# A change to a kernel

A Trainium2 kernel in raw Bass. Each change is traced through the code before it is run; then its result is given, and at the end why.

## The inputs

From the reference program:

~~~python
D_MODEL = 1024
BATCH = 1
SEQ = 256
DEPTH = 2
GRID_W = 64
CTX_LEN = 256
EPS = 1e-6
ROPE_BASE = 10000.0
ATTN_BLOCK = 128
A_HEADS = 4
A_DK = 128
A_DV = 128
A_WIDTH = A_HEADS * A_DK
HGRN_CHUNK = 16
B_HEADS = 4
B_HALF = 64
B_DV = 2 * B_HALF
B_WIDTH = B_HEADS * B_DV
EVEN_IN = 5 * A_WIDTH + 3 * B_WIDTH
C_HEADS = 16
C_KV_HEADS = 4
C_HEAD_DIM = 64
C_WINDOW = 128
ODD_IN = (C_HEADS + 2 * C_KV_HEADS) * C_HEAD_DIM
N_EXPERTS = 16
N_GROUPS = 4
EXPERTS_PER_GROUP = N_EXPERTS // N_GROUPS
TOP_K = 2
D_EXPERT = 1024
MOE_BLOCK = 128
N_EVEN = (DEPTH + 1) // 2
N_ODD = DEPTH // 2
F32 = jnp.float32
DEPTH_2 = 1
F_GROUP_W = 128
F_WIDTH = D_MODEL // 2
F_GROUPS = F_WIDTH // F_GROUP_W
D_INNER = (3 * D_MODEL) // 2
SSD_HEAD_DIM = 64
SSD_HEADS = D_INNER // SSD_HEAD_DIM
SSD_GROUPS = 4
D_STATE = 128
CONV_W = 3
CHUNK = 128
CONV_CH = D_INNER + 2 * SSD_GROUPS * D_STATE
N_BRANCH = 2
P_IN = F_WIDTH + D_INNER + CONV_CH + 2 * SSD_HEADS + N_BRANCH * D_MODEL
EC_FACTOR = 2
def setup_inputs(seed=0):
    out = dict(first_inputs(seed))
    for name, value in second_inputs(seed + 1).items():
        if name != "x":
            out[name + "_2"] = value
    return out
def setup_inputs(seed=0):
    import zlib
    import numpy as np
    out = dict(_drawn_inputs(seed))
    spreads = {}
    factors = {'hgrn_lb_logits': 3.872,
     'hgrn_onorm_g': 3.215,
     'swa_sink': 8.0,
     'norm_ffn_post_2': 4.029,
     'd_skip_2': 2.953}
    for name, (base, spread) in spreads.items():
        noise = np.random.default_rng([zlib.crc32(name.encode()), seed]).standard_normal(out[name].shape)
        drawn = base * np.exp(spread * noise) if base else spread * noise
        out[name] = __import__('jax').numpy.asarray(drawn.astype(out[name].dtype))
    for name, factor in factors.items():
        out[name] = (out[name] * factor).astype(out[name].dtype)
    return out
~~~

## The kernel

This version passes the check below. Parts that the changes do not touch are left out, as marked.

~~~python
import math
import numpy as np
import concourse.bass as bass
from concourse import mybir
P = 128
D = 1024
NS = 5
SLOT = 8 * 512
F32 = mybir.dt.float32
U32 = mybir.dt.uint32
I32 = mybir.dt.int32
F32R = mybir.dt.float32r
# ... lines 13 to 17 left out
XROWS = 23 * P
C_ID, C_LE, C_LT, C_GE, C_COS, C_SIN, C_ROT, C_NF, C_NB = 0, 128, 256, 384, 512, 768, 1024, 1152, 1280
C_IOTA, C_ONE, C_EX, C_GW, C_REP, C_SUM = 1408, 1440, 1441, 1457, 1461, 1473
C_KEEP = 1489
# ... lines 22 to 76 left out
        self.sem, self.base, self.step = sem, base, step
    def __call__(self, n):
        return self.sem, self.base + self.step * (n + 1)
class Signals:
    def __init__(self, nc):
        self.nc, self.idle, self.made = nc, {}, 0
    def new(self, name, by, step=1):
        idle = self.idle.setdefault(by, [])
        if idle:
            sem, base = idle.pop(0)
        else:
            self.made += 1
            sem, base = self.nc.alloc_semaphore(f"{name}_{self.made}"), 0
        sig = Sig(sem, base, step)
        sig.by = by
        return sig
    def retire(self, total, *sigs):
        for s in sigs:
            self.idle[s.by].append((s.sem, s.base + s.step * total))
class Steps:
    def __init__(self, eng, sem):
        self.eng, self.sem, self.n = eng, sem, 0
    def add(self, ins):
        ins.then_inc(self.sem, 1)
        self.n += 1
    @property
    def now(self):
        return self.sem, self.n
    def settle(self, ins):
        self.add(ins)
        self.eng.wait_ge(self.sem, self.n)
class Pieces:
    def __init__(self):
        self.rows, self.at = [], {}
        self.slot, self.use, self.prev, self.order, self.count = [], [], [], [], {"pe": 0, "dve": 0}
    def add(self, key, src, by, k=8, width=512):
        self.at[key] = len(self.rows)
# ... lines 114 to 135 left out
def program(nc, I, out):
    pe, dve, act, pool, sp = nc.tensor, nc.vector, nc.scalar, nc.gpsimd, nc.sync
    S = Signals(nc)
    vs = Steps(dve, nc.alloc_semaphore("vector_step"))
    gs = Steps(pool, nc.alloc_semaphore("gpsimd_step"))
    met = {e: Steps(e, nc.alloc_semaphore(f"{n}_met")) for e, n in ((pe, "tensor"), (dve, "vector"), (act, "scalar"))}
    def meet(eng):
        mine = met[eng]
        mine.add(eng.drain())
        for e, s in met.items():
            if e is not eng:
                eng.wait_ge(s.sem, mine.n)
# ... lines 148 to 152 left out
    def tile(name, words, at, dt=F32, parts=P):
        placed[0] += 1
        return nc.alloc_sbuf_tensor_at(f"{name}_{placed[0]}", [parts, words], dt, offset=low + 4 * at)[:, :]
    top = [0]
# ... lines 157 to 160 left out
    ring_t = fixed("ring", NS * SLOT)
    X0 = top[0]
    X = fixed("X", 4 * D).rearrange("p (c d) -> p c d", c=4)
    MOD = fixed("MOD", D, parts=12)
    KC = fixed("KC", C_KEEP + 7)[:, 0:C_KEEP]
    ones = fixed("ones", P)
    CT = fixed("CT", 32)
    CP0 = top[0]
# ... lines 169 to 174 stand in the diff
    A0 = top[0]
    ROOM = 22360
    ident = KC[:, C_ID:C_ID + P]
    PS = nc.alloc_psum_tensor("PS", [P, 4096], F32)[:, :]
    def bank(i, n=1):
        return PS[:, i * 512:(i + n) * 512]
    def room(name, words, at, dt=F32, parts=P):
        assert at + words <= ROOM, (name, at + words)
        return tile(name, words, A0 + at, dt, parts)
    def chunked(a, c):
        return a.rearrange("p (c n) -> p c n", c=c)
# ... lines 186 to 189 left out
    def ready_table(func):
        n = readied[0]
        readied[0] += 1
        act.activation(column(1856 + n, 1), ones[:, 0:1], func)
    XP = nc.dram_tensor("XP", [XROWS, D], F32).ap()
    YP = nc.dram_tensor("YP", [XROWS, D], F32).ap()
    M0 = nc.dram_tensor("M0", [12, D], F32).ap()
    M1 = nc.dram_tensor("M1", [12, D], F32).ap()
    M2 = nc.dram_tensor("M2", [12, D], F32).ap()
    HD = nc.dram_tensor("HD", [P, 8 * 512], F32).ap()
    def mm(o, l, r, start, stop, **kw):
        return pe.matmul(o, l, r, start=start, stop=stop, **kw)
    W = Pieces()
# ... lines 203 to 205 left out
    moe = {"g": I["moe_w_gate"], "u": I["moe_w_up"], "d": I["moe_w_down"]}
# ... lines 207 to 210 left out
    PAIRS = (("g", 0), ("g", 1), ("u", 0), ("u", 1), ("d", 0), ("d", 1))
# ... lines 212 to 239 left out
    end1 = len(W.rows)
# ... lines 241 to 261 left out
                for h in range(2):
                    for e in (e0, e0 + 1):
                        W.add((2, e, m, h), cols(last_experts[m][0, e], 0, k0=512 * h, k=4, width=D), "pe", k=4, width=D)
    end2 = len(W.rows)
# ... lines 266 to 271 stand in the diff
    cut_high = S.new("cut_high", "act")
    cut_low = S.new("cut_low", "dve")
    unit_done = S.new("unit_done", "pe")
    wide_slots = {}
    def piece(key):
        n = W.at[key]
        s, (_, _, k, width) = W.slot[n], W.rows[n]
        a = ring_t[:, s * SLOT:(s + 1) * SLOT] if s < NS else wide_slots[s]
        return chunked(a[:, 0:k * width], k), n
# ... lines 281 to 285 left out
    def landed(n):
        return landed_sems[W.slot[n]], 16 * (W.use[n] + 1)
    def consumed(n):
        return used(W.order[n])
# ... lines 290 to 307 left out
    def sync_pieces(start, end):
        for n in range(start, end):
            src, by, k, width = W.rows[n]
            before = W.prev[n]
            if before is not None and W.rows[before][1] == "pe":
                sp.wait_ge(*consumed(before))
            elif before is not None:
                sp.wait_ge(*cut_low(last_unit[before]))
            dst, _ = piece(next_key[n])
            sp.dma_start(dst, src).then_inc(landed(n)[0], 16)
    next_key = {n: key for key, n in W.at.items()}
    class Cut:
# ... lines 320 to 323 left out
        def weights(self, i):
            if self.source:
                return self.source(i)
            return piece_unit(*units[self.first + i])
        def through(self, i):
            return self.done(self.first + i)
        def scalar(self, i):
            if i >= self.n:
                return
            w, there = self.weights(i)
            act.wait_ge(*there)
            if i >= len(self.bufs):
                act.wait_ge(*self.done(self.first + i - len(self.bufs)))
            act.copy(self.bufs[i % len(self.bufs)][0], w).then_inc(self.high.sem, 1)
        def vector(self, i):
            if i >= self.n:
                return
            w, _ = self.weights(i)
            high, low = self.bufs[i % len(self.bufs)]
            dve.wait_ge(*self.high(self.first + i))
            dve.tensor_tensor(low, w, high.bitcast(F32), ALU.subtract).then_inc(self.low.sem, 1)
        def tensor_T(self, i, outs, parts, q):
# ... lines 346 to 355 left out
            last.then_inc(self.done.sem, 1)
# ... lines 357 to 376 left out
    def two(a):
        return a.rearrange("p (c t) -> p c t", c=2)
    def of_chunk(parts, c):
        return tuple((lambda k, a=a: a[:, k, c * P:(c + 1) * P]) for a in parts)
    def normed(chunks, shift, scale, U, HT, rs, squares, there=(), mod_there=()):
# ... lines 382 to 475 left out
    def small(n):
        small_top[0] += n
        return column(small_top[0] - n, n)
    def to_row(src):
        return src.rearrange("(a b) -> a b", a=1)
    def to_all(src, n):
        return to_row(src).to_broadcast([P, n])
# ... lines 483 to 485 left out
    MODS = []
# ... lines 487 to 501 left out
    mod_out = S.new("mod_out", "act_q", 16)
# ... lines 503 to 507 left out
    def mod_gpsimd(u):
        _, _, bias, gains, _, _, h = MODS[u]
        _, GB, br = mod_tiles(u)
        sl = slice(512 * h, 512 * h + 512)
# ... lines 512 to 519 left out
        for row, g in gains:
            for r in range(2):
                pool.dma_start(GB[row + r:row + r + 1, :], to_row(g)[:, sl]).then_inc(loaded.sem, 16)
    def mod_tensor(u):
        tag, half, _, _, _, js, h = MODS[u]
        sums, _, br = mod_tiles(u)
# ... lines 526 to 547 left out
    def mod_vector(u):
        tag, _, _, _, dst, js, h = MODS[u]
        sums, GB, _ = mod_tiles(u)
        for _ in js:
# ... lines 552 to 559 left out
    def mod_scalar(u):
        _, _, _, _, dst, js, h = MODS[u]
        _, GB, _ = mod_tiles(u)
        for _ in js:
# ... lines 564 to 568 left out
        for _ in g:
# ... lines 570 to 622 left out
    H = chunked(room("H", 4 * D, 0), 4)
# ... lines 624 to 662 left out
        sl = slice(2 * q, 2 * q + 2)
        act.copy(HP[0][:, sl, :], HT[:, sl, :]).then_inc(part_high.sem, 1)
    def part_vector(HT, HP, q):
        sl = slice(2 * q, 2 * q + 2)
# ... lines 667 to 768 left out
    for eng in (pe, act, dve):
# ... lines 770 to 796 left out
        e2, _, ee, kk, qq, _, _, _ = hgrn_tiles[d]
# ... lines 798 to 801 left out
        _, lt, _, _, _, A_, tA, Sf = hgrn_tiles[d]
# ... lines 803 to 827 left out
        for step, c in enumerate(chunk_order(d)):
# ... lines 829 to 858 left out
                    ins.then_inc(R["weighed"].sem, 1)
# ... lines 860 to 891 left out
        _, lt, _, _, _, A_, tA, Sf = hgrn_tiles[d]
# ... lines 893 to 906 left out
        for step, c in enumerate(chunk_order(d)):
# ... lines 908 to 942 left out
        _, lt, _, _, _, A_, tA, Sf = hgrn_tiles[d]
# ... lines 944 to 951 left out
        for step, c in enumerate(chunk_order(d)):
# ... lines 953 to 1006 left out
    def mods(one, us, at=None):
# ... lines 1008 to 1026 left out
    in_turns(hgrn_tensor(0), hgrn_tensor(1), mods(mod_tensor, range(2, 6), at=BESIDE_LEVELS))
    in_turns(hgrn_vector(0), hgrn_vector(1), mods(mod_vector, range(2, 6), at=BESIDE_LEVELS))
    in_turns(hgrn_scalar(0), hgrn_scalar(1), mods(mod_scalar, range(2, 6), at=BESIDE_LEVELS))
    for eng in (pe, act, dve):
# ... lines 1031 to 1080 left out
    for eng in (pe, act, dve):
# ... lines 1082 to 1100 left out
    NZ = XROWS // P
# ... lines 1102 to 1172 left out
        sl = slice(2 * q, 2 * q + 2)
# ... lines 1174 to 1200 left out
    for eng in (pe, act, dve):
# ... lines 1202 to 1326 left out
    for eng in (pe, act, dve):
# ... lines 1328 to 1336 left out
    gate_spread, gate_taken = S.new("gate_spread", "pe"), S.new("gate_taken", "dve")
    added, gained = S.new("added", "dve"), S.new("gained", "dve")
    x_squared = S.new("x_squared", "act")
    cutW = Cut(wo_units, 8, cut_bufs)
    def wo_tensor():
# ... lines 1342 to 1347 left out
        for r in range(2):
# ... lines 1349 to 1352 left out
            last.then_inc(gate_spread.sem, 1)
        for h in range(2):
            if h:
                pe.wait_ge(*gate_taken(1))
            for q in range(4):
                cutW.tensor(4 * h + q, [bank(4 * h + c) for c in allc], [of_chunk(YP_, c) for c in allc], q, q == 0, q == 3)
    def wo_scalar():
        for t in range(8):
            c, j = t // 2, 4 * (t % 2)
            act.wait_ge(*y_turned(t))
            act.copy(YP_[0][:, j:j + 4, c * P:(c + 1) * P], chunked(bank(t), 4)).then_inc(y_high.sem, 1)
        for i in range(8):
            cutW.scalar(i)
        for c in allc:
            act.wait_ge(*gained(4 + c))
            if c:
                act.wait_ge(*x_squared(c - 1))
            act.activation(SQ, X[:, c, :], ACT.Square, accum_out=XS[:, c:c + 1]).then_inc(x_squared.sem, 1)
    def wo_vector():
        for t in range(8):
# ... lines 1373 to 1375 left out
            dve.tensor_tensor(YP_[1][:, j:j + 4, sl], chunked(bank(t), 4), YP_[0][:, j:j + 4, sl].bitcast(F32),
                              ALU.subtract).then_inc(y_low.sem, 1)
        cutW.vector(0)
        cutW.vector(1)
        for r in range(2):
            dve.wait_ge(*gate_spread(r))
            dve.tensor_copy(gate_rows[r], bank(4 + 2 * r, 2)).then_inc(gate_taken.sem, 1)
        for h in range(2):
# ... lines 1384 to 1387 left out
            dve.wait_ge(*gate_taken(1))
            dve.wait_ge(*x_back(1))
            for c in allc:
                k = 4 * h + c
                if k > 1:
                    dve.wait_ge(*gained(k - 2))
                dve.tensor_tensor(branch[c % 2], bank(k), gate_rows[c // 2][:, sl], ALU.mult).then_inc(added.sem, 1)
                dve.wait_ge(*added(k))
                dve.tensor_tensor(X[:, c, sl], X[:, c, sl], branch[c % 2], ALU.add).then_inc(gained.sem, 1)
# ... lines 1397 to 1399 left out
    for eng in (pe, act, dve):
# ... lines 1401 to 1406 left out
    NOVER = 7
    def routed(layer, chunks, BL, zeroed, resume):
        wide = BL == P
        nch = len(chunks)
        N, Gn = 16 * nch, 4 * nch
        start = met[pe].n
        H = chunked(room("H", nch * D, 0), nch)
        HT = chunked(room("HT", nch * D, nch * D), 8)
        small_top[0] = 0
        rb, rw = small(16), small(256)
        rw3 = chunked(rw, 8)
        parts = room("logit_parts", nch * P, 2 * nch * D)
        v3 = lambda a: a.rearrange("p (c e) -> p c e", e=16)
        g4 = lambda a: a.rearrange("p (g e) -> p g e", e=4)
        c4 = lambda a: a.rearrange("p (c g) -> p c g", g=4)
        aff, sel, o1, o2, t1, t2, pos, blk, tt = (small(N) for _ in range(9))
        M = small(N + 16)
# ... lines 1424 to 1429 stand in the diff
        chance, row_turned, row_made = S.new("chances", "act"), S.new("row_turned", "pe"), S.new("row_made", "act")
        chosen, placed_ = S.new("chosen", "dve"), S.new("placed", "dve")
        sent = S.new("sent", "pool_q", 16)
        norm = normed(chunks, 6, 8, H, HT, XS, None)
        def route_gpsimd():
            after_meeting(pool, start)
            pool.memset(rw, 0.0).then_inc(rw_set.sem, 1)
            pool.wait_ge(*rw_set(0))
            pool.dma_start(rw3[:, :, 0:16], I["router_w"].rearrange("(c p) e -> p c e", p=P)).then_inc(rw_in.sem, 16)
# ... lines 1439 to 1448 stand in the diff
                        out=XP[:, :], out_offset=bass.IndirectOffsetOnAxis(ap=DST[:, k * nch + i:k * nch + i + 1], axis=0),
# ... lines 1450 to 1455 stand in the diff
            for k in range(8):
                q = k % 4
                last = mm(bank(0)[32 * q:32 * q + 32, 0:nch * P], rw3[:, k, :], HT[:, k, 0:nch * P], k < 4, k > 3, skip_group_check=True)
            last.then_inc(parts_made.sem, 1)
            for t in range(2 * nch):
                c, g = divmod(t, 2)
                if t == nch // 2:
                    route_sums()
                if t > 5:
                    pe.wait_ge(*row_made(t - 6))
# ... lines 1466 to 1471 stand in the diff
            for j in range(1, nch + 1):
                last = mm(b[:, 16 * j:N + 16], ones, M[:, 0:N + 16 - 16 * j], False, j == nch)
            last.then_inc(counted.sem, 1)
        def route_sums():
# ... lines 1476 to 1479 left out
        def route_scalar():
            def rows(ts):
                for t in ts:
                    c, g = divmod(t, 2)
                    act.wait_ge(*row_turned(t))
                    act.copy(H[:, c, 512 * g:512 * g + 512], bank(2 + t % 6)).then_inc(row_made.sem, 1)
            ready_table(ACT.Sigmoid)
            act.wait_ge(*logits(0))
            act.activation(aff, bank(1)[:, 0:N], ACT.Sigmoid).then_inc(chance.sem, 1)
            rows(range(2 * nch))
        def first_of_max(dst, val, weights, view, k):
# ... lines 1491 to 1494 left out
            vs.settle(dve.tensor_tensor(view(dst), view(dst), red.unsqueeze(2).to_broadcast([P, nch, k]), ALU.is_equal))
        def route_vector():
            for s in norm.ready:
                dve.wait_ge(*s)
            dve.wait_ge(*parts_made(0))
# ... lines 1500 to 1505 stand in the diff
            s4 = g4(sel)
            h2, l2 = hi.rearrange("p (g e) -> p g e", e=2), lo.rearrange("p (g e) -> p g e", e=2)
            vs.settle(dve.tensor_tensor(h2, s4[:, :, 0:2], s4[:, :, 2:4], ALU.max))
# ... lines 1509 to 1514 left out
            first_of_max(gt, gs_, KC[:, C_GW:C_GW + 4], c4, 4)
            vs.settle(dve.tensor_scalar(gt, gt, 1.0, 2 * BIG, ALU.subtract, ALU.mult))
            vs.settle(dve.tensor_tensor(g4(t1), g4(sel), gt.unsqueeze(2).to_broadcast([P, Gn, 4]), ALU.add))
            first_of_max(o1, t1, ew, v3, 16)
# ... lines 1519 to 1524 stand in the diff
            vs.settle(dve.tensor_tensor(den, wk[0], wk[1], ALU.add))
            vs.settle(dve.reciprocal(den, den))
            for k in range(2):
# ... lines 1528 to 1534 stand in the diff
            vs.settle(dve.tensor_tensor_scan(inc, ones[:, 0:16], exc, 0.0, ALU.mult, ALU.add))
            vs.settle(dve.tensor_tensor(exc, inc, exc, ALU.subtract))
            vs.settle(dve.tensor_scalar(blk, pos, float(BL), None, ALU.is_ge))
            for q in (2.0 * BL, 3.0 * BL):
                vs.settle(dve.scalar_tensor_tensor(out=blk, in0=pos, scalar=q, in1=blk, op0=ALU.is_ge, op1=ALU.add))
# ... lines 1540 to 1547 left out
            for k, o in enumerate((o1, o2)):
                vs.settle(dve.tensor_tensor(t2, o, t1, ALU.mult))
                vs.settle(dve.tensor_reduce(rowf[:, k * nch:(k + 1) * nch], v3(t2), AX.X, ALU.add))
            dve.tensor_copy(DST[:, 0:2 * nch], rowf).then_inc(placed_.sem, 1)
            for j in range(NOVER):
                vs.settle(dve.tensor_scalar(t2[:, 0:16], inc, float(j), None, ALU.is_le))
# ... lines 1554 to 1560 stand in the diff
        norm.vector()
        route_tensor()
        route_scalar()
# ... lines 1564 to 1570 stand in the diff
        by8 = lambda a: chunked(a, 8)
        if wide:
            xeT = [[by8(room("xeT", 1024, 2048 * i + 1024 * j, F32R)) for j in range(2)] for i in range(2)]
            hidT = [by8(room("hidT", 1024, 4096 + 1024 * j, F32R)) for j in range(2)]
            bufs = [[room("cut", 1024, 6144 + 2048 * i + 1024 * j, F32R) for j in range(2)] for i in range(4)]
            xe = [room("xe", D, 14336 + D * i) for i in range(2)]
            hid = [room("hid", D, 16384 + D * i) for i in range(2)]
            yo = [room("yo", D, 18432 + D * i) for i in range(2)]
        else:
            xeT = [by8(room("xeT", 512, 512 * i)) for i in range(2)]
            hidT = [by8(room("hidT", 512, 1024 + 512 * i)) for i in range(2)]
            xe = [room("xe", D, 2048 + D * i) for i in range(2)]
            hid = [room("hid", 512, 4096 + 512 * i) for i in range(2)]
            yo = [room("yo", 512, 5120), tile("yo", 512, CP0)]
        order = (("g", 0), ("g", 1), ("u", 0), ("u", 1), ("d", 0), ("d", 1))
        class Blocks:
# ... lines 1587 to 1608 left out
            def __getitem__(self, at):
                m, mt, h = at
# ... lines 1611 to 1616 left out
            def unit(self, i):
                m, j = divmod(i, 24)
                w, there, _ = self[m, "gud"[j // 8], j // 4 % 2]
# ... lines 1620 to 1636 left out
        def wide_turn_scalar(B, t, dst, j):
            act.wait_ge(*B.turned(t))
            act.copy(dst[0][:, j:j + 4, :], chunked(bank(6 + t % 2), 4)).then_inc(B.high.sem, 1)
        def wide_turn_vector(B, t, dst, j):
            dve.wait_ge(*B.high(t))
            dve.tensor_tensor(dst[1][:, j:j + 4, :], chunked(bank(6 + t % 2), 4), dst[0][:, j:j + 4, :].bitcast(F32),
                              ALU.subtract).then_inc(B.low.sem, 1)
# ... lines 1644 to 1653 left out
        def wide_hid_tensor(B, m):
            for h in range(2):
                pe.wait_ge(*B.hidden(2 * m + h))
# ... lines 1657 to 1663 left out
        def wide_product(B, m, mt, ks=range(8)):
# ... lines 1665 to 1672 left out
        def wide_cuts_scalar(B, m, mt, ks=range(8), end=24 * 16):
# ... lines 1674 to 1676 left out
        def wide_cuts_vector(B, m, mt, ks=range(8), end=24 * 16):
# ... lines 1678 to 1800 left out
        def narrow_pair(B, m, mt, T, b):
            for part in range(2):
                w, there, _ = B[m, mt, part]
# ... lines 1804 to 1889 left out
        for eng in (pe, act, dve):
            meet(eng)
        for eng in (pool, sp):
            after_meeting(eng, met[pe].n)
        many = nc.values_load(OE[0:1, 8:9], min_val=0, max_val=NOVER)
# ... lines 1895 to 1941 left out
        for eng in (pe, act, dve):
# ... lines 1943 to 1953 left out
        fg = room("final_g", D, 8192)
        groups = sorted({c // 2 for c in chunks})
        row_in = [S.new(f"row_in_{i}", "pool_q", 16) for i in range(nch)]
        mod_in2 = S.new("mod_next", "pool_q", 16)
        fg_in = S.new("final_in", "pool_q", 16) if layer else None
        gate_spread, scaled = S.new("gate_spread", "pe"), S.new("scaled", "act")
        gained, x_squared = S.new("gained", "dve"), S.new("x_squared", "act")
# ... lines 1961 to 1969 left out
                pool.dma_start(fg, to_all(I["final_norm_g"], D)).then_inc(fg_in.sem, 16)
# ... lines 1971 to 2003 left out
        for eng in (pe, act, dve):
# ... lines 2005 to 2009 left out
    mod_there, _, _ = routed(0, allc, P, xp_zero(2 * NZ - 17), (end0, moe1 + NS))
    HT = chunked(room("HT", 8 * 512, 0), 8)
    H = chunked(room("H", 4 * D, 4096), 4)
# ... lines 2013 to 2102 left out
    for eng in (pe, act, dve):
# ... lines 2104 to 2210 left out
    for eng in (pe, act, dve):
# ... lines 2212 to 2220 left out
    gate_spread, gate_taken = S.new("gate_spread", "pe"), S.new("gate_taken", "dve")
    projected, added, gained = S.new("projected", "pe"), S.new("added", "dve"), S.new("gained", "dve")
    x_squared = S.new("x_squared", "act")
# ... lines 2224 to 2258 left out
    for eng in (pe, act, dve):
# ... lines 2260 to 2279 left out
    mod_there, fg_there, fg = routed(1, xc, 64, None, (end1, moe2))
# ... lines 2281 to 2306 left out
    H = chunked(room("H", 4 * D, 4096), 4)
# ... lines 2308 to 2403 left out
        def silu(i):
            ch = chunk_at(i)
            T = 512 if ch < 16 else 256
            act.wait_ge(*conv_done(i))
            act.activation(conv_dst(ch)[:, 0:T], cv[ch % 4][:, 0:T], ACT.Silu).then_inc(conv_silu.sem, 1)
# ... lines 2409 to 2486 left out
    for eng in (pe, act, dve):
# ... lines 2488 to 2499 left out
    STATES = (("to", 0, 2, True), ("to", 1, 3, True), ("to", 0, 3, False), ("to", 1, 2, False), ("from", 0, 0, True),
              ("from", 1, 1, True), ("to", 0, 0, False), ("to", 1, 1, False), ("from", 0, 1, False), ("from", 1, 0, False))
    weighted, op_made, op_taken = S.new("weighted", "dve"), S.new("op_made", "pe"), S.new("op_taken", "dve")
# ... lines 2503 to 2524 left out
        for k, (_, d, c, _) in enumerate(STATES[0:2]):
# ... lines 2526 to 2537 left out
        def weigh(n):
            _, d, c, _ = STATES[into[n]]
            if n > 1:
                dve.wait_ge(*op_made(into[n - 2]))
            dve.tensor_tensor(heads(XWs[n % 2]), heads(XH[:, c, :]),
                              WS[:, c * 48 + d * 24:c * 48 + d * 24 + 24].unsqueeze(2).to_broadcast([P, 24, 64]),
                              ALU.mult).then_inc(weighted.sem, 1)
# ... lines 2545 to 2575 left out
    for eng in (pe, act, dve):
# ... lines 2577 to 2586 left out
    weighed, y_made, y_added = S.new("weighed", "dve"), S.new("y_made", "pe"), S.new("y_added", "dve")
# ... lines 2588 to 2628 left out
        def weigh(u):
            v = 12 * c + u
            dd, ww = decay[v % 3], WW[v % 3]
            dve.wait_ge(*decay_exped(v))
            if v > 2:
                dve.wait_ge(*y_made(v - 3))
            both = dd.rearrange("p (h d t) -> p h d t", h=2, d=2)
            vs.settle(dve.tensor_tensor(two(ww), both[:, :, 0, :], both[:, :, 1, :], ALU.add))
            dve.tensor_tensor(two(ww), two(ww), CB[:, u // 3 * P:(u // 3 + 1) * P].unsqueeze(1).to_broadcast([P, 2, P]),
                              ALU.mult).then_inc(weighed.sem, 1)
# ... lines 2639 to 2662 left out
    for eng in (pe, act, dve):
# ... lines 2664 to 2697 left out
    m_turned, gate_spread = S.new("m_turned", "pe"), S.new("gate_spread", "pe")
# ... lines 2699 to 2701 left out
    gained, x_squared = S.new("gained", "dve"), S.new("x_squared", "act")
# ... lines 2703 to 2981 left out
    for eng in (pe, act, dve):
# ... lines 2983 to 2989 left out
    rs, rw = small(8), small(256)
# ... lines 2991 to 2995 left out
    H, HT2 = chunked(room("H", 2 * D, 13312), 2), chunked(X[:, 2:4, :].rearrange("p c d -> p (c d)"), 8)
# ... lines 2997 to 3002 left out
    hid = [X[:, 2 + i, :] for i in range(2)]
    hidT = [chunked(room("hidT", D, 13312 + D * i), 8) for i in range(2)]
# ... lines 3005 to 3007 left out
    row_turned, row_made, row_low = S.new("row_turned", "pe"), S.new("row_made", "act"), S.new("row_low", "dve")
    logits, af_turned, pz_turned, xe_made, sw_turned = (S.new(n, "pe") for n in (
        "logits", "affinity_turned", "places_turned", "xe_made", "sw_turned"))
    shifted, af_made, placed_, picked, sw_made = (S.new(n, "dve") for n in (
        "shifted", "affinities", "places", "picked", "sw_made"))
# ... lines 3013 to 3142 left out
    for eng in (pe, act, dve):
# ... lines 3144 to 3149 left out
    silu_, hidden, h_turned, h_taken = S.new("silu", "act"), S.new("hidden", "dve"), S.new("h_turned", "pe"), S.new("h_taken", "dve")
    ye_taken, summed = S.new("ye_taken", "act"), S.new("tokens_summed", "pe")
    gate_spread, gate_taken = S.new("gate_spread", "pe"), S.new("gate_taken", "dve")
# ... lines 3153 to 3261 left out
~~~

## The check

Each version is built for the chip and then run in the instruction-level simulator with its race detector on. The run must end, and the outputs must be finite and agree with the reference within bounds. A version can fail by a data race, a semaphore race, a deadlock, NaN or inf, wrong values, a read of memory that it has not written, or a refusal by the build. The simulator fills memory that was never written with NaN and refuses most reads of bytes that still belong to an earlier tile.

## Change 1, to the kernel above

~~~diff
--- before.py
+++ after.py
@@ -169,6 +169,7 @@
     CP = fixed("CP", 672).rearrange("p (a c n) -> p a c n", a=2, c=8)
     SM = fixed("SM", 2304)
     XS = fixed("XS", 4, room=8)
+    SQ0 = top[0]
     SQ = fixed("SQ", D, mybir.dt.bfloat16, room=D // 2)
     DST = fixed("DST", 8, U32)
     OE = fixed("OE", 16, I32, parts=1)
@@ -266,6 +267,8 @@
     W.place(range(NS), 0, end0)
     W.place(range(NS), end0, end1, extra=(5, 6, 7, 10), first=moe1 + NS)
     W.place(range(3), end1, moe2)
+    for n in range(end1, end1 + 3):
+        W.prev[n] = max(i for i in range(end1) if W.slot[i] == W.slot[n])
     W.place((), moe2, end2, extra=(3, 4, 8, 11, 9), once=(9,), first=moe2 + 3, going=moe2 - 3)
     landed_sems = [nc.alloc_semaphore(f"piece_landed_{n}") for n in range(12)]
     used = S.new("piece_used", "pe")
@@ -1424,6 +1427,16 @@
         hi, lo, mid, gs_, gt = small(2 * Gn), small(2 * Gn), small(Gn), small(Gn), small(Gn)
         red, den, wk, rowf = small(nch), small(nch), [small(nch), small(nch)], small(2 * nch)
         cnt, inc, exc, ew, oe = (small(16) for _ in range(5))
+        oe_made = S.new("oe_made", "dve")
+        if not wide:
+            mod_in2 = S.new("mod_next", "pool_q", 16)
+            reach, share, firsts = small(N), small(N), small(64)
+            picks = [small(2 * 64) for _ in range(2)]
+            shares_T = [small(2 * P) for _ in range(2)]
+            weighted = rw
+            gate_twice = tile("gate_twice", 512, SQ0)
+            picked, bank_read, gate_taken = (S.new(n, "dve") for n in ("picked", "bank_read", "gate_taken"))
+            gate_spread = S.new("gate_spread", "pe")
         rb_in, rw_in = S.new("router_b_in", "pool_q", 16), S.new("router_w_in", "pool_q", 16)
         rw_set, parts_made, parts_kept = S.new("router_w_set", "pool"), S.new("logit_parts", "pe"), S.new("logit_parts_kept", "dve")
         logits, counted = S.new("logits", "pe"), S.new("counted", "pe")
@@ -1439,10 +1452,14 @@
             pool.dma_start(rb, to_all(I["router_b"], 16)).then_inc(rb_in.sem, 16)
             if layer:
                 second_inputs_gpsimd()
+            if not wide:
+                pool.wait_ge(*mod_out(5))
+                pool.wait_ge(*gate_spread(0))
+                pool.dma_start(MOD, M2).then_inc(mod_in2.sem, 16)
+                return
             pool.wait_ge(*placed_(0))
             pool.wait_ge(*row_made(2 * nch - 1))
-            if zeroed:
-                pool.wait_ge(*zeroed)
+            pool.wait_ge(*zeroed)
             for i, c in enumerate(chunks):
                 for k in range(2):
                     pool.indirect_dma_start(
@@ -1450,6 +1467,11 @@
                         in_=H[:, c, :], in_offset=None).then_inc(sent.sem, 16)
             pool.wait_ge(*sent(2 * nch - 1))
         def route_tensor():
+            if not wide:
+                for h in range(2):
+                    last = mm(bank(6)[64 * h:64 * h + 64, :], ident[0:12, 10:11].to_broadcast([12, 64]),
+                              MOD[:, h * 512:h * 512 + 512], True, True)
+                last.then_inc(gate_spread.sem, 1)
             pe.wait_ge(*rw_in(0))
             for s in norm.ready:
                 pe.wait_ge(*s)
@@ -1466,6 +1488,9 @@
                 for j in range(4):
                     last = pe.transpose(bank(2 + t % 6)[:, j * P:(j + 1) * P], HT[:, 4 * g + j, c * P:(c + 1) * P], ident)
                 last.then_inc(row_turned.sem, 1)
+            if not wide:
+                mm(bank(7)[:, 0:64], ones, KC[:, C_LE:C_LE + 64], True, True)
+                pe.wait_ge(*row_made(2 * nch - 1))
             pe.wait_ge(*chosen(0))
             b = bank(1)[:, 128:128 + N + 16]
             mm(b, KC[:, C_LT:C_LT + P], M, True, False)
@@ -1500,6 +1525,9 @@
             dve.tensor_copy(parts, bank(0)[:, 0:nch * P]).then_inc(parts_kept.sem, 1)
             dve.memset(M[:, N:N + 16], 0.0)
             vs.settle(dve.tensor_scalar(ew, KC[:, C_EX:C_EX + 16], -1.0, 16.0, ALU.mult, ALU.add))
+            if not wide:
+                dve.wait_ge(*gate_spread(0))
+                dve.tensor_copy(gate_twice, bank(6)).then_inc(gate_taken.sem, 1)
             dve.wait_ge(*chance(0))
             dve.wait_ge(*rb_in(0))
             vs.settle(dve.tensor_tensor(v3(sel), v3(aff), rb.unsqueeze(1).to_broadcast([P, nch, 16]), ALU.add))
@@ -1519,6 +1547,12 @@
             vs.settle(dve.scalar_tensor_tensor(out=t1, in0=o1, scalar=-4 * BIG, in1=t1, op0=ALU.mult, op1=ALU.add))
             first_of_max(o2, t1, ew, v3, 16)
             dve.tensor_tensor(M[:, 0:N], o1, o2, ALU.add).then_inc(chosen.sem, 1)
+            if not wide:
+                dve.wait_ge(*counted(0))
+                vs.settle(dve.scalar_tensor_tensor(out=reach, in0=bank(1)[:, 128:128 + N], scalar=1.0, in1=M[:, 0:N],
+                                                   op0=ALU.add, op1=ALU.mult))
+                pick(0, bank(7)[:, 0:64])
+                dve.tensor_copy(firsts, bank(7)[:, 0:64])
             for k, o in enumerate((o1, o2)):
                 vs.settle(dve.tensor_tensor(t2, o, aff, ALU.mult))
                 vs.settle(dve.tensor_reduce(wk[k], v3(t2), AX.X, ALU.add))
@@ -1528,7 +1562,13 @@
                 vs.settle(dve.tensor_tensor(wk[k], wk[k], den, ALU.mult))
             dve.wait_ge(*counted(0))
             vs.settle(dve.tensor_copy(pos, bank(1)[:, 128:128 + N]))
-            vs.settle(dve.tensor_copy(cnt, bank(1)[:, 128 + N:144 + N]))
+            if not wide:
+                dve.tensor_copy(cnt, bank(1)[:, 128 + N:144 + N]).then_inc(bank_read.sem, 1)
+                dve.wait_ge(*bank_read(0))
+                vs.settle(dve.tensor_tensor(share, M[:, 0:N], aff, ALU.mult))
+                vs.settle(dve.tensor_tensor(v3(share), v3(share), den.unsqueeze(2).to_broadcast([P, nch, 16]), ALU.mult))
+            else:
+                vs.settle(dve.tensor_copy(cnt, bank(1)[:, 128 + N:144 + N]))
             vs.settle(dve.tensor_scalar(exc, cnt, float(BL), None, ALU.is_gt))
             for q in (2.0 * BL, 3.0 * BL):
                 vs.settle(dve.scalar_tensor_tensor(out=exc, in0=cnt, scalar=q, in1=exc, op0=ALU.is_gt, op1=ALU.add))
@@ -1554,7 +1594,275 @@
                 vs.settle(dve.tensor_reduce(oe[:, j:j + 1], t2[:, 0:16], AX.X, ALU.add))
             vs.settle(dve.tensor_scalar(oe[:, 0:NOVER], oe[:, 0:NOVER], 15.0, None, ALU.min))
             dve.tensor_copy(OE[0:1, 0:NOVER], oe[0:1, 0:NOVER])
-            dve.tensor_copy(OE[0:1, 8:9], inc[0:1, 15:16])
+            dve.tensor_copy(OE[0:1, 8:9], inc[0:1, 15:16]).then_inc(oe_made.sem, 1)
+        def pick(m, places):
+            dve.tensor_tensor(two(picks[m % 2]), places.unsqueeze(1).to_broadcast([P, 2, 64]),
+                              v3(reach)[:, :, m:m + 1].to_broadcast([P, 2, 64]), ALU.is_equal).then_inc(picked.sem, 1)
+        def near_experts():
+            by8 = lambda a: chunked(a, 8)
+            xeT = [by8(room("xeT", 512, 2048 + 512 * i)) for i in range(2)]
+            hid = [room("hid", 512, 3072 + 512 * i) for i in range(2)]
+            hidT = [by8(room("hidT", 512, 4096 + 512 * i)) for i in range(2)]
+            yo = [room("yo", 512, 5120), tile("yo", 512, CP0)]
+            x_turned, x_taken = S.new("x_turned", "pe"), S.new("x_taken", "act")
+            silu, hidden = S.new("silu", "act"), S.new("hidden", "dve")
+            h_turned, h_taken = S.new("h_turned", "pe"), S.new("h_taken", "dve")
+            weighed, share_turned, share_taken = S.new("weighed", "dve"), S.new("share_turned", "pe"), S.new("share_taken", "act")
+            y, summed = S.new("y", "dve"), S.new("summed", "pe")
+            gained, x_squared = S.new("gained", "dve"), S.new("x_squared", "act")
+            fg_in = S.new("final_in", "pool_q", 16)
+            fg = room("final_g", D, 8192)
+            def weights(m, mt, h):
+                w, n = piece((1, m, mt, h))
+                return w, landed(n), consumed(n)
+            def pick_tensor(m):
+                pe.wait_ge(*picked(m))
+                if m:
+                    pe.wait_ge(*silu(m - 1))
+                for k in range(8):
+                    for c in range(2):
+                        last = mm(bank(0)[:, 64 * k:64 * k + 64], H[:, c, k * P:(k + 1) * P],
+                                  picks[m % 2][:, 64 * c:64 * c + 64], c == 0, c == 1)
+                last.then_inc(x_turned.sem, 1)
+            def product(m, mt, T, b):
+                for part in range(2):
+                    w, there, _ = weights(m, mt, part)
+                    pe.wait_ge(*there)
+                    for k in range(4):
+                        c = 4 * part + k
+                        for h in range(2):
+                            last = mm(b[64 * h:64 * h + 64, :], T[:, c, :], w[:, k, 512 * h:512 * h + 512], c == 0, c == 7)
+                    last.then_inc(used.sem, 1)
+            def sum_tensor(m):
+                i = m % 2
+                pe.wait_ge(*y(m))
+                pe.wait_ge(*share_taken(m))
+                for c in range(2):
+                    for h in range(2):
+                        sl = slice(64 * h, 64 * h + 64)
+                        last = mm(bank(4 + 2 * c + h), shares_T[i][sl, c * P:(c + 1) * P], yo[i][sl, :], m == 0, m == 15)
+                last.then_inc(summed.sem, 1)
+            def near_tensor(m):
+                i = m % 2
+                pe.wait_ge(*x_taken(m))
+                product(m, "g", xeT[i], bank(0))
+                if m:
+                    sum_tensor(m - 1)
+                else:
+                    pe.wait_ge(*bank_read(0))
+                product(m, "u", xeT[i], bank(1))
+                if m < 15:
+                    pick_tensor(m + 1)
+                pe.wait_ge(*hidden(m))
+                if m:
+                    pe.wait_ge(*h_taken(m - 1))
+                for j in range(4):
+                    last = pe.transpose(bank(3)[:, j * P:(j + 1) * P], hid[i][:, j * P:(j + 1) * P], ident)
+                last.then_inc(h_turned.sem, 1)
+                pe.wait_ge(*weighed(m))
+                for c in range(2):
+                    last = pe.transpose(bank(1)[:, c * P:(c + 1) * P], weighted[:, c * P:(c + 1) * P], ident)
+                last.then_inc(share_turned.sem, 1)
+                pe.wait_ge(*h_taken(m))
+                if m:
+                    pe.wait_ge(*y(m - 1))
+                product(m, "d", hidT[i], bank(2))
+            def take_scalar(m):
+                act.wait_ge(*x_turned(m))
+                act.copy(xeT[m % 2], chunked(bank(0), 8)).then_inc(x_taken.sem, 1)
+            def near_scalar(m):
+                i = m % 2
+                act.wait_ge(*weights(m, "g", 1)[2])
+                act.activation(hid[i], bank(0), ACT.Silu).then_inc(silu.sem, 1)
+                if m < 15:
+                    take_scalar(m + 1)
+                act.wait_ge(*share_turned(m))
+                act.copy(shares_T[i], bank(1)[:, 0:2 * P]).then_inc(share_taken.sem, 1)
+            def weigh(m):
+                if m:
+                    dve.wait_ge(*share_turned(m - 1))
+                dve.wait_ge(*picked(m))
+                for c in range(2):
+                    last = dve.tensor_scalar(two(weighted[:, c * P:(c + 1) * P]),
+                                             picks[m % 2][:, 64 * c:64 * c + 64].unsqueeze(1).to_broadcast([P, 2, 64]),
+                                             share[:, 16 * c + m:16 * c + m + 1], None, ALU.mult)
+                last.then_inc(weighed.sem, 1)
+            def near_vector(m):
+                i = m % 2
+                if m < 15:
+                    if m:
+                        dve.wait_ge(*x_turned(m - 1))
+                    pick(m + 1, firsts)
+                weigh(m)
+                dve.wait_ge(*weights(m, "u", 1)[2])
+                dve.wait_ge(*silu(m))
+                dve.tensor_tensor(hid[i], hid[i], bank(1), ALU.mult).then_inc(hidden.sem, 1)
+                dve.wait_ge(*h_turned(m))
+                dve.tensor_copy(hidT[i].rearrange("p (h j) t -> p j h t", h=2),
+                                bank(3).rearrange("p (j h t) -> p j h t", j=4, h=2)).then_inc(h_taken.sem, 1)
+                dve.wait_ge(*weights(m, "d", 1)[2])
+                dve.wait_ge(*gate_taken(0))
+                dve.tensor_tensor(yo[i], bank(2), gate_twice, ALU.mult).then_inc(y.sem, 1)
+            dve.wait_ge(*bank_read(0))
+            pick_tensor(0)
+            take_scalar(0)
+            for m in range(8):
+                near_tensor(m)
+                near_scalar(m)
+                near_vector(m)
+            for eng in (pe, act, dve, pool, sp):
+                eng.wait_ge(*oe_made(0))
+            many = nc.values_load(OE[0:1, 8:9], min_val=0, max_val=NOVER)
+            for m in range(8, 16):
+                near_tensor(m)
+                near_scalar(m)
+                near_vector(m)
+            sum_tensor(15)
+            late = lambda name, by, step=1: S.new("late_" + name, "late_" + by, step)
+            late_xe = [room("xe", D, 10240 + D * i) for i in range(2)]
+            late_rows = [room("row", D, 12288 + D * i) for i in range(4)]
+            late_sent, late_xe_in = late("sent", "pool_q", 16), [late(f"xe_in_{i}", "sp_q", 16) for i in range(2)]
+            late_in = [late(f"piece_in_{i}", "sp_q", 16) for i in range(NS)]
+            late_used, late_x_turned, late_h_turned = late("piece_used", "pe"), late("x_turned", "pe"), late("h_turned", "pe")
+            late_x_taken, late_silu = late("x_taken", "act"), late("silu", "act")
+            late_hidden, late_h_taken, late_y = late("hidden", "dve"), late("h_taken", "dve"), late("y", "dve")
+            late_stored = [late(f"stored_{i}", "act_q", 16) for i in range(2)]
+            late_done, late_back, late_found = late("done", "act"), late("rows_back", "pool_q", 16), late("found", "dve")
+            ls = Steps(dve, nc.alloc_semaphore("late_step"))
+            def late_piece(m, mt, h):
+                k = PAIRS.index((mt, h))
+                w = chunked(ring_t[:, k % NS * SLOT:(k % NS + 1) * SLOT], 4)
+                return w, late_in[k % NS](m if k % NS else 2 * m + k // NS), late_used(6 * m + k)
+            def late_product(m, mt, T, b):
+                for part in range(2):
+                    w, there, _ = late_piece(m, mt, part)
+                    pe.wait_ge(*there)
+                    for k in range(4):
+                        c = 4 * part + k
+                        for h in range(2):
+                            last = mm(b[64 * h:64 * h + 64, :], T[:, c, :], w[:, k, 512 * h:512 * h + 512], c == 0, c == 7)
+                    last.then_inc(late_used.sem, 1)
+            def late_gpsimd():
+                pool.wait_ge(*placed_(0))
+                pool.wait_ge(*row_made(2 * nch - 1))
+                for i, c in enumerate(chunks):
+                    for k in range(2):
+                        pool.indirect_dma_start(
+                            out=XP[:, :], out_offset=bass.IndirectOffsetOnAxis(ap=DST[:, k * nch + i:k * nch + i + 1], axis=0),
+                            in_=H[:, c, :], in_offset=None).then_inc(late_sent.sem, 16)
+            def late_sync(m):
+                expert = nc.sync.value_load(OE[0:1, m:m + 1], min_val=0, max_val=15)
+                if m == 0:
+                    sp.wait_ge(*late_sent(2 * nch - 1))
+                    sp.wait_ge(*consumed(end1 - 1))
+                if m > 1:
+                    sp.wait_ge(*late_x_turned(m - 2))
+                sp.dma_start(late_xe[m % 2][0:BL, :], XP[(m + 16) * BL:(m + 17) * BL, :]).then_inc(late_xe_in[m % 2].sem, 16)
+                for k, (mt, h) in enumerate(PAIRS):
+                    if k >= NS:
+                        sp.wait_ge(*late_used(6 * m + k - NS))
+                    elif m:
+                        sp.wait_ge(*late_used(6 * m - 6 + (k if k else NS)))
+                    v = moe[mt][layer].rearrange("e (c p) n -> p e c n", p=P)
+                    sp.dma_start(ring_t[:, k % NS * SLOT:(k % NS + 1) * SLOT].rearrange("p (e c n) -> p e c n", e=1, c=4),
+                                 v[:, bass.ds(expert, 1), 4 * h:4 * h + 4, :]).then_inc(late_in[k % NS].sem, 16)
+            def late_tensor(m):
+                i = m % 2
+                pe.wait_ge(*late_xe_in[i](m // 2))
+                for j in range(8):
+                    last = pe.transpose(bank(3)[:, j * 64:(j + 1) * 64], late_xe[i][0:64, j * P:(j + 1) * P], ident[0:64, 0:64])
+                last.then_inc(late_x_turned.sem, 1)
+                pe.wait_ge(*late_x_taken(m))
+                late_product(m, "g", xeT[i], bank(0))
+                late_product(m, "u", xeT[i], bank(1))
+                pe.wait_ge(*late_hidden(m))
+                for j in range(4):
+                    last = pe.transpose(bank(3)[:, j * P:(j + 1) * P], hid[i][:, j * P:(j + 1) * P], ident)
+                last.then_inc(late_h_turned.sem, 1)
+                pe.wait_ge(*late_h_taken(m))
+                if m:
+                    pe.wait_ge(*late_y(m - 1))
+                late_product(m, "d", hidT[i], bank(2))
+            def late_scalar(m):
+                i = m % 2
+                act.wait_ge(*late_x_turned(m))
+                act.copy(xeT[i], chunked(bank(3), 8)).then_inc(late_x_taken.sem, 1)
+                act.wait_ge(*late_piece(m, "g", 1)[2])
+                act.activation(hid[i], bank(0), ACT.Silu).then_inc(late_silu.sem, 1)
+                act.wait_ge(*late_y(m))
+                for h in range(2):
+                    act.dma_start(YP[(m + 16) * 64:(m + 17) * 64, 512 * h:512 * h + 512],
+                                  yo[i][64 * h:64 * h + 64, :]).then_inc(late_stored[i].sem, 16)
+                act.wait_ge(*late_stored[i](2 * (m // 2) + 1))
+            def late_vector(m):
+                i = m % 2
+                dve.wait_ge(*late_piece(m, "u", 1)[2])
+                dve.wait_ge(*late_silu(m))
+                dve.tensor_tensor(hid[i], hid[i], bank(1), ALU.mult).then_inc(late_hidden.sem, 1)
+                dve.wait_ge(*late_h_turned(m))
+                dve.tensor_copy(hidT[i].rearrange("p (h j) t -> p j h t", h=2),
+                                bank(3).rearrange("p (j h t) -> p j h t", j=4, h=2)).then_inc(late_h_taken.sem, 1)
+                dve.wait_ge(*late_piece(m, "d", 1)[2])
+                if m > 1:
+                    dve.wait_ge(*late_stored[i](2 * (m // 2) - 1))
+                dve.tensor_tensor(yo[i], bank(2), gate_twice, ALU.mult).then_inc(late_y.sem, 1)
+            def late_block(m):
+                late_sync(m)
+                late_tensor(m)
+                late_scalar(m)
+                late_vector(m)
+                if m + 1 < NOVER:
+                    with nc.If(many > m + 1):
+                        late_block(m + 1)
+                    with nc.Else():
+                        pass
+                sp.wait_ge(*late_used(6 * m + 5))
+            def late_sums():
+                act.drain().then_inc(late_done.sem, 1)
+                there, at = t1[:, 0:2 * nch], t1[:, 2 * nch:4 * nch]
+                ls.settle(dve.tensor_scalar(there, rowf, 16.0 * BL, None, ALU.is_ge))
+                ls.settle(dve.tensor_scalar(at, rowf, 16.0 * BL, None, ALU.subtract))
+                ls.settle(dve.tensor_tensor(at, at, there, ALU.mult))
+                ls.settle(dve.tensor_scalar(at, at, 16.0 * BL, None, ALU.add))
+                dve.wait_ge(*late_sent(2 * nch - 1))
+                dve.tensor_copy(DST[:, 0:2 * nch], at).then_inc(late_found.sem, 1)
+                for k in range(2):
+                    ls.settle(dve.tensor_tensor(wk[k], wk[k], there[:, k * nch:(k + 1) * nch], ALU.mult))
+                pool.wait_ge(*late_done(0))
+                pool.wait_ge(*late_found(0))
+                for n in range(2 * nch):
+                    pool.indirect_dma_start(
+                        out=late_rows[n], out_offset=None, in_=YP[:, :],
+                        in_offset=bass.IndirectOffsetOnAxis(ap=DST[:, n:n + 1], axis=0)).then_inc(late_back.sem, 16)
+                dve.wait_ge(*late_back(2 * nch - 1))
+                for i, c in enumerate(chunks):
+                    for k in range(2):
+                        ls.settle(dve.scalar_tensor_tensor(out=X[:, c, :], in0=late_rows[k * nch + i], scalar=wk[k][:, i:i + 1],
+                                                           in1=X[:, c, :], op0=ALU.mult, op1=ALU.add))
+            with nc.If(many > 0):
+                late_gpsimd()
+                late_block(0)
+                late_sums()
+            with nc.Else():
+                pass
+            pool.wait_ge(*consumed(end1 - 1))
+            pool.dma_start(fg, to_all(I["final_norm_g"], D)).then_inc(fg_in.sem, 16)
+            dve.wait_ge(*summed(15))
+            for c in chunks:
+                dve.tensor_tensor(X[:, c, :], X[:, c, :], bank(4 + 2 * c, 2), ALU.add).then_inc(gained.sem, 1)
+            ready_table(ACT.Sqrt)
+            for i, c in enumerate(chunks):
+                act.wait_ge(*gained(i))
+                if i:
+                    act.wait_ge(*x_squared(i - 1))
+                act.activation(SQ, X[:, c, :], ACT.Square, accum_out=XS[:, c:c + 1]).then_inc(x_squared.sem, 1)
+            sync_pieces(*resume)
+            for eng in (pe, act, dve):
+                meet(eng)
+            S.retire(16, picked, x_turned, x_taken, silu, hidden, h_turned, h_taken, weighed, share_turned, share_taken, y, summed)
+            S.retire(1, bank_read, oe_made, gate_spread, gate_taken, mod_in2, fg_in)
+            S.retire(nch, gained, x_squared)
+            return mod_in2(0), fg_in(0), fg
         route_gpsimd()
         norm.tensor()
         norm.scalar()
@@ -1564,7 +1872,10 @@
         route_vector()
         S.retire(1, rb_in, rw_in, rw_set, parts_made, parts_kept, logits, counted, chance, chosen, placed_)
         S.retire(2 * nch, row_turned, row_made)
+        if not wide:
+            return near_experts()
         S.retire(2 * nch, sent)
+        S.retire(1, oe_made)
         for eng in (pe, act, dve):
             eng.wait_ge(*sent(2 * nch - 1))
             meet(eng)
~~~

### Trace

1. The diff, hunk by hunk.
- 169: `SQ0` records the offset of `SQ` (512 words).
- 266: `W.prev` of pieces `end1..end1+2` is set to the last earlier piece in the same slot.
- 1424: new `oe_made`; for the narrow layer new `small` columns, `weighted = rw`, `gate_twice` over `SQ0`, four signals.
- 1439: narrow gpsimd reloads `MOD` from `M2` and returns; wide always waits on `zeroed`.
- 1450, 1466: gate spread into bank 6, a matmul into `bank(7)[:, 0:64]`, a wait on `row_made`.
- 1500 to 1528: `gate_twice`, `reach`, `pick(0)`, `firsts`, `share`, `bank_read`.
- 1554: `near_experts`, banks 0 to 7, `nc.If` blocks, `late_` signals.
- 1564: early return; retire of `oe_made`.

2. Column space. With nch = 2, N = 32, Gn = 8: 272 + 288 + 48 + 56 + 12 + 80 = 756 old words, and 128 + 256 + 512 = 896 new ones. The total of 1652 stays under the 1856 used by `ready_table`. The highest room, `12288 + 4096`, is below 22360.

3. Gate spread. Can `MOD` be overwritten under a reader? The reload waits on `gate_spread(0)`, whose increment rides the last matmul, and matmuls complete in program order. The norm's reads of `MOD` rows 6 and 8 stand in lines left out. Bank 6 is copied after `gate_spread(0)`; the row transposes use `bank(2 + t % 6)` for t = 0 to 3, banks 2 to 5, so bank 6 is untouched until `sum_tensor(0)`. That one waits on `y(0)`, which follows `gate_taken(0)`. `gate_twice` aliases `SQ`; the last Square comes after `gained`, hence after `y(15)`.

4. Bank 7. `ones` times the `C_LE` triangle gives 1..64 or 64 down, depending on constants that are left out; 1..64 matches `reach = (pos + 1) * M`. The vector reads come after `counted(0)`, a later matmul. `sum_tensor(0)` writes banks 4 to 7 after `y(0)`, a later vector completion than the `firsts` copy. `pick(1, firsts)` reads `firsts` after many `vs.settle` waits. Bank 1: `product(0, "u")` waits on `bank_read(0)`, the last vector read there. The copy to `pos` of the wide path is unchanged.

5. Bank 0 over the loop. The tensor order for trip m is g(m), sum(m-1), u(m), pick(m+1), hid turn, share turn, d(m). `pick_tensor(m+1)` waits on `silu(m)`, and g(m+1) waits on `x_taken(m+1)`, so both hand-overs of bank 0 are closed. For m = 0, `picked(0)` follows the vector copy of `parts` out of bank 0. The eight groups in bank 0 are each opened and closed before the next begins (c = 0, 1), so clearing the written-bits loses nothing. The `product` halves sit in different quadrants.

6. Bank 1 over the loop. u(m) writes it, the vector multiply reads it, and the share transposes come after `pe.wait_ge(*hidden(m))`. Then `act.copy(shares_T[i], bank(1)[:, 0:2 * P])` reads it. Does u(m+1) wait for that copy? `sum_tensor(m)` precedes it and holds `pe.wait_ge(*share_taken(m))`, which closes trips 1 to 15. Banks 2 and 3 are closed by `y(m - 1)` and `h_taken(m - 1)`.

7. Double buffers. `picks[(m+1) % 2]` was read by `pick_tensor(m-1)`, and `x_turned(m - 1)` is waited for. At m = 0 there is no earlier reader. `weighted` waits on `share_turned(m - 1)`. `shares_T[i]` written at m was read by sum(m-2), which precedes share turn m on the tensor engine. `yo[i]` at m follows `consumed` of d(m), which is later than sum(m-2). `hid[i]` under Silu at m follows g(m), later than hid turn m-2. `xeT` at offset 2048 and up overlays `HT`; the first write follows `x_turned(0)`, a later matmul than all readers of `HT` on the tensor engine. `hidT` at 4096 overlays `parts`, read by `route_sums` earlier. Every such pair has its line.

8. Deadlock by hand. m = 0: vector pick(1), weigh(0), then waits for u(0) and `silu(0)`; tensor reaches pick(1) needing `picked(1)` and `silu(0)`, both available. m = 7 and m = 15 repeat this; at 15 no pick is issued, `picked` totals 1 + 15 = 16 and `summed` totals 15 + 1 = 16, matching the retire. The `used` count is two per product in the order g0, g1, u0, u1, d0, d1, as in `PAIRS`. The `values_load` at m = 8 needs the sync engine to have issued its pieces of layer 1; it waits only on `oe_made(0)`, so the compute engines are not held by it. Where those pieces are issued is left out.

9. Recycled semaphores. The retire of `placed_`, `row_made`, `counted`, `logits`, `chance` happens before `near_experts` allocates signals. Reuse pops the oldest idle entry. Can a recycled semaphore be incremented while an old wait is still open? `late_gpsimd` waits on `placed_(0)` and `row_made(3)`, possibly after a new owner has pushed the count further. Those waits are issued only when `many > 0`, and a new owner has pushed the count only when those two entries are popped; the idle lists depend on lines left out. In the wide layer `oe_made` is incremented, never waited on in printed lines, and retired before a `meet`, which orders it.

10. The late path, taken when an expert holds more than 64 of 512 picks (mean 32). The scatter sends all four index columns to `XP` after `placed_(0)`. Block rows `(m + 16) * 64` are loaded after `late_sent(3)`; the narrow call never zeroed `XP`, but rows up to 23 * 64 lie inside what layer 0 zeroed. Slot counts: slot 0 serves k = 0 and k = 5, index `2 * m + k // NS`; the waits `late_used(6m - 6 + k)` and `6m - 1` for k = 0 match the last user. The first `late_product(0, "u")` writes bank 1 after `sum_tensor(15)` waited on `share_taken(15)`. Bank 3 at late m = 0 follows d(15), which waited on `h_taken(15)`. The gather clamps non-late tokens to row 1024, which block 0 wrote, with weight zero. `late_xe` at 10240 does not meet `fg` at 8192 to 9216. The late `yo[0]` write follows later matmuls than sum(14). The block loop holds together.

11. Tail. `fg` is loaded after `consumed(end1 - 1)`; what held room 8192 earlier stands in lines left out. The add uses `bank(4 + 2 * c, 2)` with c from `chunks`, while `sum_tensor` uses c = 0, 1. `H` has nch chunks and is indexed `H[:, c, :]` by `chunks` in the passing code, so `xc` is 0, 1. The add has one PSUM input. The second Square waits on `x_squared(0)`. `sync_pieces(end1, moe2)` now waits through the new `W.prev` on the last consumer of slots 0 to 2; after a late path, `late_used(6 * m + 5)` is waited for on the sync engine at each block end.

12. Same-engine neighbours. In `weigh`, `picked(m)` is waited for before `picks` is read, and `share` is settled. `pick(m+1)` overwrites `picks` read by `weigh(m-1)`; between them the vector engine waited on tensor results that come after `weighed(m-1)`: `consumed` of d(m-1) implies it, since the share turn precedes d. In `sum_tensor`, h = 0 and h = 1 are different row tiles, and they write different banks, as the Trainium skill's page "PSUM — Partial Sum Buffer" requires; c = 0 and c = 1 also differ.

13. Weighing. No printed line shows a fault that is certain. The open risks are a recycled semaphore under the late waits, the norm's reads of `MOD` against the reload, and the old narrow weights in the extra slots overlapping the new rooms, all decided in lines left out. The riskiest printed access is u(m+1) writing bank 1 against the scalar copy of the shares, closed by `pe.wait_ge(*share_taken(m))` in `sum_tensor`. The forecast is that the version passes.

Verdict before the run: it passes the check (chance of passing: 60 in 100).

### Result

The version passed the check. It also gave the right result on a Trainium2 chip.

## Why change 1 passed

A near version failed with a data race:

~~~text
PsumBankConflict: PSUM bank conflict (core 0): Activation READ(PS) and the earlier PE WRITE(PS) both use PSUM bank 1, partitions 0-31, and nothing orders them: the earlier instruction is PE instruction #5576 and engine Activation is only synchronized with PE instructions through #5563.
Prior Instruction I-15703 :  PE Matmult out=[dt.float32@PS_set+768:[[4096, 128], [1, 64]]] in=[dt.float32@KC_4_52_set+128:[[1496, 128], [1, 64]], dt.float32@ones_5_53_set:[[128, 128], [1, 128]]] start_tensor_calc=True stop_tensor_calc=True tile_size=(128, 128) tile_position=(0, 0) 
[cut]
~~~

From that version to this one:

~~~diff
--- before.py
+++ after.py
@@ -1490,5 +1490,5 @@
                 last.then_inc(row_turned.sem, 1)
             if not wide:
-                mm(bank(1)[:, 256:320], ones, KC[:, C_LE:C_LE + 64], True, True)
+                mm(bank(7)[:, 0:64], ones, KC[:, C_LE:C_LE + 64], True, True)
                 pe.wait_ge(*row_made(2 * nch - 1))
             pe.wait_ge(*chosen(0))
@@ -1552,6 +1552,6 @@
                 vs.settle(dve.scalar_tensor_tensor(out=reach, in0=bank(1)[:, 128:128 + N], scalar=1.0, in1=M[:, 0:N],
                                                    op0=ALU.add, op1=ALU.mult))
-                pick(0, bank(1)[:, 256:320])
-                dve.tensor_copy(firsts, bank(1)[:, 256:320])
+                pick(0, bank(7)[:, 0:64])
+                dve.tensor_copy(firsts, bank(7)[:, 0:64])
             for k, o in enumerate((o1, o2)):
                 vs.settle(dve.tensor_tensor(t2, o, aff, ALU.mult))
~~~

The fragile place is the early matmul `mm(bank(7)[:, 0:64], ones, KC[:, C_LE:C_LE + 64], True, True)`, issued after the row transposes with no wait in front of it. The near version aimed it at `bank(1)[:, 256:320]`. The message names that matmul: `PS_set+768` is 512 + 256, 64 columns wide, and `KC_4_52_set+128` is `C_LE`. The printed part does not name the Activation read. It is likely `act.activation(aff, bank(1)[:, 0:N], ACT.Sigmoid)`, which waits only on `logits(0)`.

Columns 0 to 31 and 256 to 319 are disjoint. The rule comes from the Trainium skill's page "PSUM — Partial Sum Buffer": two engines on one bank and 32-partition quadrant collide even at different addresses. The message agrees with it. The near version on a chip: not run.

The Sigmoid read also stands in the passing kernel. There the next printed matmul into bank 1 follows `pe.wait_ge(*chosen(0))`, and `chosen` follows `dve.wait_ge(*chance(0))`.

In bank 7 the write meets no printed reader that is unordered with it: the row transposes use banks 2 to 5 for t = 0 to 3. `pick(0, bank(7)[:, 0:64])` and the `firsts` copy follow `dve.wait_ge(*counted(0))`, raised by a later matmul. `sum_tensor(0)` overwrites bank 7 only after `y(0)`.

The trace in hindsight. The forecast was right. Two details are false, and the forecast does not rest on either. Step 1 counts four new signals for the narrow layer, but with `mod_in2` there are five. Step 4 offers 64 down as the other reading of `C_LE`, but a sum over 128 partitions of the opposite triangle would give 128 down to 65. Step 4 decided it by ordering the reads and the overwrite of bank 7. It did not set that unguarded matmul against the Sigmoid read of bank 1, and step 13 ranked u(m+1) riskiest instead.

The result settles, for these inputs, the `MOD` reload against the norm and the `C_LE` values. Whether `many > 0` held is not shown, so the late path of step 10 and the recycled-semaphore doubt of step 9 stay open.

Left-out lines or a guess carried step 3 (the norm's banks), step 8 (`values_load`), step 10 (the zeroed `XP` rows) and step 11 (room 8192).

To carry over. When a change adds a matmul with no wait in front of it, list every Scalar and Vector access to the same PSUM bank and quadrant that can be in flight, whatever its columns. Either a semaphore chain orders each one, or the output needs a bank or quadrant that none of them uses.
